# A change to a kernel

A Trainium2 kernel in raw Bass. Each change is traced through the code before it is run; then its result is given, and at the end why.

## The inputs

From the reference program:

~~~python
D_MODEL = 1024
BATCH = 1
SEQ = 512
DEPTH = 2
CHUNK = 64
N_A_LAYERS = DEPTH // 2
N_B_LAYERS = DEPTH - N_A_LAYERS
SSM_EXPAND = 2
SSM_D_INNER = SSM_EXPAND * D_MODEL
SSM_HEAD_DIM = 64
SSM_HEADS = SSM_D_INNER // SSM_HEAD_DIM
SSM_GROUPS = 4
SSM_STATE = 128
SSM_CONV = 4
SSM_GN = SSM_GROUPS * SSM_STATE
SSM_CONV_DIM = SSM_D_INNER + 2 * SSM_GN
SSM_IN_DIM = SSM_D_INNER + SSM_CONV_DIM + SSM_HEADS
ATTN_HEAD_DIM = 64
ATTN_HEADS = D_MODEL // ATTN_HEAD_DIM
Q_BLOCK = 128
N_EXPERTS = 64
TOP_K = 8
N_EXPERT_GROUPS = 8
TOPK_GROUPS = 4
EXPERT_DIM = D_MODEL // 8
SHARED_DIM = EXPERT_DIM
ROUTED_SCALE = 2.5
EXPERT_BLOCK = 8
DN_ALPHA = (2.0 * DEPTH) ** 0.25
DN_BETA = (8.0 * DEPTH) ** -0.25
LN_EPS = 1e-5
RMS_EPS = 1e-5
kernel_name = "yoco_mamba2_fox_moe_deepnorm_adaln"
F32 = jnp.float32
~~~

The reference program's inputs, by name, type and shape:

~~~text
x: float32 [1, 512, 1024]
c: float32 [1, 1024]
ada_w: float32 [2, 1024, 6144]
ada_b: float32 [2, 6144]
ln1_g: float32 [2, 1024]
ln1_b: float32 [2, 1024]
ln2_g: float32 [2, 1024]
ln2_b: float32 [2, 1024]
ssm_w_in: float32 [1, 1024, 5152]
ssm_conv_w: float32 [1, 4, 3072]
ssm_conv_b: float32 [1, 3072]
ssm_dt_bias: float32 [1, 32]
ssm_a_log: float32 [1, 32]
ssm_d: float32 [1, 32]
ssm_norm_w: float32 [1, 2048]
ssm_w_out: float32 [1, 2048, 1024]
kv_ada_w: float32 [1024, 2048]
kv_ada_b: float32 [2048]
kv_w: float32 [1024, 2064]
kv_fb: float32 [16]
attn_w_q: float32 [1, 1024, 1024]
attn_w_o: float32 [1, 1024, 1024]
moe_w_router: float32 [2, 1024, 64]
moe_bias: float32 [2, 64]
moe_w1: float32 [2, 64, 1024, 128]
moe_w3: float32 [2, 64, 1024, 128]
moe_w2: float32 [2, 64, 128, 1024]
moe_ws1: float32 [2, 1024, 128]
moe_ws3: float32 [2, 1024, 128]
moe_ws2: float32 [2, 128, 1024]
~~~

## The kernel

This version passes the check below. Parts that the changes do not touch are left out, as marked.

~~~python
from contextlib import ExitStack
import concourse.bass as bass
from concourse import mybir
F32 = mybir.dt.float32
BF16 = mybir.dt.bfloat16
I32 = mybir.dt.int32
ALU = mybir.AluOpType
ACT = mybir.ActivationFunctionType
AX = mybir.AxisListType.X
P = 128
D = 1024
S = 512
T = S // P
KC = D // P
DI = 2048
HEADS = 32
HD = 64
GROUPS = 4
NST = 128
GH = HEADS // GROUPS
GW = GH * HD
GN = GROUPS * NST
CONV = 4
XBC = DI + 2 * GN
XT = DI // P
CT = XBC // P
AH = 16
E = 64
EG = 8
EPG = E // EG
TOPG = 4
TOPK = 8
F = D // 8
ROUTED_SCALE = 2.5
ALPHA = 4.0 ** 0.25
EPS = 1e-5
ASCALE = HD ** -0.5
BIG = 1.0e30
# ... lines 39 to 45 stand in the diff
          attn_w_q, attn_w_o, moe_w_router, moe_bias, moe_w1, moe_w3, moe_w2, moe_ws1, moe_ws3,
          moe_ws2, out):
    ctx = ExitStack()
    with ctx:
        def sb(name, shape, dt=F32):
            return ctx.enter_context(nc.sbuf_tensor(name, shape, dt))
        def sem(name):
            return ctx.enter_context(nc.semaphore(name))
        KB = 256
        arena = sb("arena", [P, 191 * KB])
        def view(kb, *dims):
            n = 1
            for d in dims:
                n *= d
            v = arena[:, int(kb * KB):int(kb * KB) + n]
            names = "abcd"[:len(dims)]
            if len(dims) == 1:
                return v
            return v.rearrange(f"p ({' '.join(names)}) -> p {' '.join(names)}",
                               **dict(zip(names[1:], dims[1:])))
        X = view(0, T, D)
        HT = view(16, KC, S)
        ring = [view(143 + 16 * r, KC, 512) for r in range(RING)]
        exp_w = [view(95 + 12 * r, 3, 1024) for r in range(SLOTS)]
        xbcT = view(32, CT, S)
        zs = view(80, T, DI)
        ada_dve = view(120, KC, 512)
        ada_pool = [view(80 + 16 * i, KC, 512) for i in range(2)]
        ada_acc = [view(116 + 2 * i, 512) for i in range(2)]
        conv_acc = [view(112 + 2 * i, S) for i in range(2)]
# ... lines 76 to 82 left out
        CBm = [view(137 + 0.5 * i, P) for i in range(2)]
        state = view(16, GROUPS, GW)
        yg = [view(24 + 2 * i, GW) for i in range(2)]
        yoff = [view(28 + 2 * i, GW) for i in range(2)]
        kT = [view(32, KC, S), view(96, KC, S)]
        vtok = view(48, T, D)
        qT = [view(64, KC, S), view(120, KC, S)]
        otok = view(80, T, D)
        causal = view(112, S)
        cumfT = [view(114 + 2 * i, S) for i in range(2)]
        lower = [view(175 + 2 * i, S) for i in range(3)]
        prob = [view(181 + 2 * i, S) for i in range(3)]
        probT = [view(187 + 2 * i, T, P) for i in range(2)]
        OWN_HALF = (slice(0, HD), slice(HD, P))
        OTHER_HALF = (slice(HD, P), slice(0, HD))
        ROW_K, ROW_Q = (HD, 0), (HD + 1, 1)
        g1bc = view(139, D)
        w_last = view(80, KC, 512)
        gated_y = [view(96 + 2 * n, 512) for n in range(2)]
        N = view(104, T, D)
        lnrow_mix = [view(120, D), view(124, D)]
        NARROW = E + 2 * F
        w_narrow = view(128, KC, NARROW)
        HTm = [HT, view(32, KC, S)]
        SH = view(48, T, D)
        g2bc = view(76, D)
        ws2 = view(84, D)
        aS = view(92, S)
        xg = [view(32 + 4 * i, D) for i in range(4)]
        xeT = [view(80 + 4 * i, KC, P) for i in range(2)]
# ... lines 113 to 124 stand in the diff
        gcmp = [view(71 + i, T, EG, EG) for i in range(2)]
        pos = view(72, T, E)
        def view_b(kb, *dims):
            v = view(kb, dims[0] * dims[1] // 2).bitcast(BF16)
            return v.rearrange("p (a b) -> p a b", b=dims[1])
        mask_b = view_b(73, T, E)
        onehot = [view_b(kb, T, P) for kb in (73.5, 69, 70, 71)]
        ident = sb("ident", [P, P])
        upper = sb("upper", [P, P])
        after = sb("after", [P, P])
        ones = sb("ones", [P, P])
        before_b = sb("before_b", [P, P], BF16)
        ones_b = sb("ones_b", [P, P], BF16)
        slot_no = sb("slot_no", [P, P], BF16)
        low8 = sb("low8", [P, EG, EG])
        cols = sb("cols", [P, 3, P])
        bcs = sb("bcs", [P, 240])
        condT = sb("condT", [P, KC])
        mod = sb("mod", [P, 112])
        wdt = view(139, KC, HEADS)
        ga = sb("ga", [P, T, F])
        lncol = sb("lncol", [P, 2, 4, KC])
        nbias = sb("nbias", [P, T])
        dtx = sb("dtx", [P, T, HEADS])
        dts = sb("dts", [P, T, HEADS])
        dA = sb("dA", [P, T, HEADS])
        negA = sb("negA", [P, HEADS])
        sp_all = sb("sp", [P, 4, P])
        sp = [sp_all[:, i, :] for i in range(4)]
# ... lines 154 to 170 left out
        gk = sb("gk", [P, T, TOPK])
# ... lines 172 to 186 left out
        rows_dram = nc.dram_tensor("h2_rows", [S, D], F32, kind="Internal").ap()
        mod_dram = nc.dram_tensor("mod_rows", [112, P], F32, kind="Internal").ap()
        part_dram = nc.dram_tensor("expert_rows", [S * TOPK, D], F32, kind="Internal").ap()
# ... lines 190 to 199 left out
        filled = [sem(f"filled{b}") for b in range(8)]
        drained = [sem(f"drained{b}") for b in range(8)]
        ring_in = [sem(f"ring_in{r}") for r in range(RING)]
# ... lines 203 to 239 left out
        last_in = sem("last_in")
        narrow_in = sem("narrow_in")
        ws2_in = sem("ws2_in")
        sig_ready = sem("sig_ready")
        bc_ready = sem("bc_ready")
        res_ready = sem("res_ready")
        sd_ready = sem("sd_ready")
        var_ready = sem("var_ready")
        lnrow_in = sem("lnrow_in")
        ln_scaled = sem("ln_scaled")
        x_scaled = sem("x_scaled")
        base_ready = sem("base_ready")
        x_ready = sem("x_ready")
        h2_out = sem("h2_out")
        mask_ready = sem("mask_ready")
        onehot_ready = sem("onehot_ready")
        dest_ready = sem("dest_ready")
        table_ready = sem("table_ready")
        most_ready = sem("most_ready")
        more = [{name: sem(f"more_{name}{l}") for name in (
            "onehot", "dest", "idx", "rows", "turned", "moved", "weights", "up", "silu", "gated", "down", "yrow",
            "sent", "step", "carried", "over_in", "over_step", "over_added")} for l in range(2)]
        idx_ready = sem("idx_ready")
        xg_in = [sem(f"xg_in{i}") for i in range(4)]
        y_out = [sem(f"y_out{i}") for i in range(YROWS)]
        s1_ready = sem("s1_ready")
        part_in = [sem(f"part_in{i}") for i in range(TOPK - 1)]
        last_part_in = [sem(f"last_part_in{t}") for t in range(T)]
        part_added = sem("part_added")
        zero_ready = sem("zero_ready")
        zeros_out = sem("zeros_out")
        gates_ready = sem("gates_ready")
        gdiag_ready = sem("gdiag_ready")
        q_zeros = sem("q_zeros")
        cumf_rows = sem("cumf_rows")
        prob_ready = sem("prob_ready")
        logf_ready = sem("logf_ready")
        out_done = sem("out_done")
        MARK = {}
        def until_sent(eng, l, i):
            for b in range(YROWS):
                if i >= b:
                    eng.wait_ge(y_out[b], 16 * ((i - b) // YROWS + 1) + 16 * (E // YROWS) * l)
        def in_order(v):
            return v.rearrange("p (q k) -> p q k", k=KC)
        def by_chunk(v):
            return v.rearrange("p (k q) -> p q k", k=KC)
        def until_filled(eng, key):
            b, n = MARK[key]
            eng.wait_ge(filled[b], n)
            return psum[:, b, :]
        def until_drained(eng, key):
            b, n = MARK[key]
            eng.wait_ge(drained[b], n)
        MORE = ([(0, 0, 8, 0)], [(0, 8, 32, 0), (1, 0, 16, 32), (2, 0, 10, 48)])
        MORE_UNITS = (8, 58)
        OVER = (P + 1) * P - 1
        def when_more(eng, l, blocks, over=None):
            eng.wait_ge(most_ready, l + 1)
            for stage in range(2):
                key = eng.value_load(more_keyi[0:1, stage:stage + 1])
                with eng.If(key > OVER):
                    blocks(stage)
                with eng.Else():
                    eng.nop()
            if over is not None:
# ... lines 306 to 319 left out
        for n in range(2):
            for kh in range(2):
                items.append((("w_out", n, kh), cols_of(ssm_w_out[0][D * kh:D * (kh + 1), :], 512 * n)))
# ... lines 323 to 339 left out
        for n in range(3):
            items.append((("vw", n), cols_of(kv_w, D + V_FROM[n], V_COLS[n])))
# ... lines 342 to 365 left out
        def _(pe):
# ... lines 367 to 373 left out
            def fill(ins, b, key):
                ins.then_inc(filled[b], 1)
                MARK[key] = (b, uses[b])
            def take(key):
# ... lines 378 to 383 left out
                pe.wait_ge(ring_in[i % RING], 16 * sum(LOADS.get(items[v][0], 1) for v in range(i % RING, i + 1, RING)))
                return ring[i % RING], ("item", i)
# ... lines 386 to 472 left out
            def scan_a(q):
                ch, g = divmod(q, GROUPS)
# ... lines 475 to 494 left out
            def scan_b(q):
                ch, g = divmod(q, GROUPS)
# ... lines 497 to 579 left out
            def experts(l):
                def turn_gated(tiles):
                    for t in tiles:
                        until_drained(pe, ("narrow", l, t))
                    ps = claim(2)
                    for t in tiles:
                        mm = pe.transpose(ps[:, tok(t)], ga[:, t, :], ident[:, :])
                    fill(mm, 2, ("aT", l, tiles[0]))
# ... lines 588 to 621 left out
                base = list(uses)
                ebase = E * l
                def rows_in(g, u):
                    i = SLOTS * g + u
                    pe.wait_ge(xg_in[u % 4], 16 * (2 * g + u // 4 + 1 + ebase // 4))
                    for half in range(2):
                        b = 4 * half
                        pe.wait_ge(drained[b], base[b] + i)
# ... lines 630 to 632 left out
                        mm.then_inc(filled[b], 1)
                def up(g, u, last=False):
                    i = SLOTS * g + u
                    pe.wait_ge(exp_in[u], 48 * (g + 1 + l * (E // SLOTS)))
                    pe.wait_ge(drained[0], base[0] + i + 1)
                    pe.wait_ge(drained[4], base[4] + i + 1)
                    for n in range(2):
                        b = 1 + 4 * n + u % 2
                        pe.wait_ge(drained[b], base[b] + 4 * g + u // 2)
# ... lines 642 to 653 left out
                        mm.then_inc(filled[b], 1)
                def down(g, u):
                    i = SLOTS * g + u
                    b = 5 + u % 2
                    pe.wait_ge(drained[b], base[b] + 4 * g + u // 2 + 1)
                    for n in range(2):
                        b = 3 + 4 * n
                        pe.wait_ge(drained[b], base[b] + i)
                        mm = pe.matmul(psum[:, b, :], aT[u % 2], exp_w[u][:, 2, 512 * n:512 * n + 512],
                                       start=True, stop=True)
                        mm.then_inc(filled[b], 1)
# ... lines 665 to 679 left out
                def more_blocks(stage):
                    done = more[l]
                    if stage == 0:
                        for b in range(8):
                            n = E if b in (0, 4, 3, 7) else E // 2
                            pe.wait_ge(drained[b], base[b] + n)
# ... lines 686 to 699 left out
                                mm = pe.matmul(psum[:, 2 + n, 0:P], w[:, k, :], xeT[0][:, k, :],
                                               start=(k == 0), stop=(k == KC - 1))
                        mm.then_inc(done["up"], 1)
                        pe.wait_ge(done["gated"], i + 1)
                        for n in range(2):
                            mm = pe.matmul(psum[:, 4 + n, :], aT[0], exp_w[SLOTS - 1][:, 2, 512 * n:512 * n + 512], start=True, stop=True)
                        mm.then_inc(done["down"], 1)
                    for b, j0, j1, before in MORE[stage]:
                        with pe.Fori(j0, j1) as j:
                            unit(before + j)
                    pe.wait_ge(done["yrow"], 2 * MORE_UNITS[stage])
                when_more(pe, l, more_blocks)
                MARK[("loop", l)] = list(base)
                for b in (0, 4, 3, 7):
                    uses[b] += E
                for b in (1, 2, 5, 6):
                    uses[b] += E // 2
                for b in range(8):
                    claim(b)
                for k in range(DVE_ROWS, TOPK):
                    pe.wait_ge(gdiag_ready, (TOPK - DVE_ROWS) * l + k - DVE_ROWS + 1)
                    if k < TOPK - 1:
                        pe.wait_ge(part_in[k], 16 * (l + 1))
                    for t in range(T):
                        if k == TOPK - 1:
                            pe.wait_ge(last_part_in[t], 16 * (l + 1))
                        for n in range(2):
                            mm = pe.matmul(psum[:, 2 * t + n, :], gdiag[T * (k - DVE_ROWS) + t],
                                           rank[k][:, t, 512 * n:512 * n + 512],
                                           start=(k == DVE_ROWS), stop=(k == TOPK - 1))
                            if k == TOPK - 1:
                                fill(mm, 2 * t + n, ("parts", l, t, n))
            experts(0)
            def attention():
                def ready(t):
                    pe.wait_ge(x_ready, T + t + 1)
                turn("uT", X, ready)
                for t in range(T):
                    turned("uT", t)
                nb = 0
                for n in range(2):
                    w, tag = take(("kvw", n))
                    for j in range(4):
                        b = (0, 1, 2, 3)[nb % 4]
                        nb += 1
                        ps = claim(b)
                        for k in range(KC):
                            mm = pe.matmul(ps[:, :], w[:, k, P * j:P * j + P], HT[:, k, :],
                                           start=(k == 0), stop=(k == KC - 1))
                        fill(mm, b, ("kT", 4 * n + j))
                    done_item(tag, ("kT", 4 * n + 3))
                for n in range(3):
                    w, tag = take(("vw", n))
                    own = AH if n == 0 else 0
                    width = own + V_COLS[n]
                    for t in range(T):
                        b = (0, 1, 2, 3)[nb % 4]
                        nb += 1
                        ps = claim(b)
                        for k in range(KC):
                            mm = pe.matmul(ps[:, 0:width], HT[:, k, tok(t)], w[:, k, 0:width],
                                           start=(k == 0), stop=(k == KC - 1))
                        fill(mm, b, ("v", n, t))
                    done_item(tag, ("v", n, T - 1))
# ... lines 764 to 797 left out
                def scores_of(n):
                    h, i = divmod(n, T)
# ... lines 800 to 804 left out
                def turn_probs(n):
                    h, i = divmod(n, T)
# ... lines 807 to 811 left out
                def weigh(n):
                    h, i = divmod(n, T)
# ... lines 814 to 854 left out
        def _(act):
# ... lines 856 to 960 left out
            def segments(q, half):
                ch, g = divmod(q, GROUPS)
# ... lines 963 to 966 left out
            def scan_exps(q):
                ch, g = divmod(q, GROUPS)
# ... lines 969 to 980 left out
            def square(q):
                ch, g = divmod(q, GROUPS)
# ... lines 983 to 1014 left out
            def experts(l):
                def move_gated(tiles):
                    key = ("aT", l, tiles[0])
                    ps = until_filled(act, key)
                    cols_ = slice(P * tiles[0], P * tiles[-1] + P)
                    act.activation(aS[:, cols_], ps[:, cols_], ACT.Copy).then_inc(drained[MARK[key][0]], 1)
                def move_shared(t):
                    for n in range(2):
                        move(("shared", l, t, n), SH[:, t, 512 * n:512 * n + 512])
                move_gated(range(T - 1))
                for t in range(T - 1):
                    move_shared(t)
                move_gated([T - 1])
                for t in range(T):
                    act.wait_ge(x_ready, T * 2 * l + t + 1)
                    act.activation(X[:, t, :], X[:, t, :], ACT.Copy, scale=ALPHA).then_inc(x_scaled, 1)
                move_shared(T - 1)
                base = MARK[("loop", l)]
                def rows_in(g, u):
                    for half in range(2):
                        b = 4 * half
                        act.wait_ge(filled[b], base[b] + SLOTS * g + u + 1)
                        for j in range(4):
                            k = 4 * half + j
                            ins = act.activation(xeT[u % 2][:, k, :], psum[:, b, P * j:P * j + P], ACT.Identity,
                                                 scale=h_scale(l, k), bias=h_shift(l, k))
                        ins.then_inc(drained[b], 1)
                def silu(g, u):
                    b = 1 + u % 2
                    act.wait_ge(filled[b], base[b] + 4 * g + u // 2 + 1)
# ... lines 1045 to 1050 stand in the diff
                def group(g, last=False):
                    for u in range(SLOTS):
                        if not (last and u == SLOTS - 1):
                            rows_in(*((g, u + 1) if u + 1 < SLOTS else (g + 1, 0)))
                        silu(g, u)
                        if last and u > DVE_ROWS:
                            diagonal(u - 1)
                rows_in(0, 0)
                group(0)
                with act.Fori(1, NG - 1) as g:
                    group(g)
                group(NG - 1, last=True)
                def more_blocks(stage):
                    done = more[l]
                    def unit(i):
                        act.wait_ge(done["turned"], i + 1)
                        for half in range(2):
                            for j in range(4):
                                k = 4 * half + j
                                ins = act.activation(xeT[0][:, k, :], psum[:, half, P * j:P * j + P], ACT.Identity,
                                                     scale=h_scale(l, k), bias=h_shift(l, k))
                            ins.then_inc(done["moved"], 1)
                        act.wait_ge(done["up"], i + 1)
                        act.activation(s1[0], psum[:, 2, 0:P], ACT.Silu).then_inc(done["silu"], 1)
                    for b, j0, j1, before in MORE[stage]:
                        with act.Fori(j0, j1) as j:
                            unit(before + j)
                when_more(act, l, more_blocks)
                diagonal(TOPK - 1)
                for t in range(T):
                    root(2 * l + 1, t)
                    act.wait_ge(tail_bias_ready, T * l + t + 1)
                    act.activation(X[:, t, :], SH[:, t, :], ACT.Identity,
                                   scale=rstd[:, t:t + 1], bias=nbias[:, t:t + 1]).then_inc(tail_ready, 1)
            def attention():
# ... lines 1086 to 1107 left out
                def soften(n):
                    h, i = divmod(n, T)
# ... lines 1110 to 1125 left out
        def _(dve):
            steps = [0]
            def step(ins):
                ins.then_inc(dve_step, 1)
                steps[0] += 1
            def settle():
                dve.wait_ge(dve_step, steps[0])
# ... lines 1133 to 1255 left out
            def scan_a(q):
                ch, g = divmod(q, GROUPS)
# ... lines 1258 to 1276 left out
            def scan_b(q):
                ch, g = divmod(q, GROUPS)
# ... lines 1279 to 1440 left out
            def experts(l):
# ... lines 1442 to 1488 left out
                                                  ALU.add, ALU.max))
                    settle()
                    step(dve.tensor_scalar(load_expert, load_expert, P - 1, None, ALU.bitwise_and))
                    settle()
                    dve.tensor_copy(more_keyi[:, :], more_key[:, :]).then_inc(most_ready, 1)
                def gates_whole():
                    step(dve.tensor_tensor(gate[:, :, :], mask[:, :, :], scores[:, :, :], ALU.mult))
                    settle()
                    step(dve.tensor_reduce(gsum[:, :], gate[:, :, :], AX, ALU.add))
                    settle()
                    step(dve.reciprocal(gsum[:, :], gsum[:, :]))
                    settle()
                    for t in range(T):
                        ins = dve.tensor_scalar(gate[:, t, :], gate[:, t, :], gsum[:, t:t + 1], ROUTED_SCALE, ALU.mult, ALU.mult)
                    step(ins)
                    settle()
                    step(dve.scalar_tensor_tensor(gate_main[:, :, :].rearrange("p a b -> p (a b)"),
                                                  pos[:, :, :].rearrange("p a b -> p (a b)"), float(P),
                                                  gate[:, :, :].rearrange("p a b -> p (a b)"), ALU.is_lt, ALU.mult))
                    settle()
                def gates_of(k):
                    step(dve.scalar_tensor_tensor(sel[:, :, :].rearrange("p a b -> p (a b)"),
                                                  krank[:, :, :].rearrange("p a b -> p (a b)"), float(k),
                                                  gate_main[:, :, :].rearrange("p a b -> p (a b)"), ALU.is_equal, ALU.mult))
                    settle()
                    ins = dve.tensor_reduce(gk[:, :, k], sel[:, :, :], AX, ALU.add)
                    if k < DVE_ROWS:
                        step(ins)
                        settle()
# ... lines 1518 to 1538 stand in the diff
                    i = SLOTS * g + u
                    dve.wait_ge(filled[b], base[b] + 4 * g + u // 2 + 1)
                    if not last:
                        write_table(i + SLOTS, psum[:, b, :])
                    dve.wait_ge(drained[1 + u % 2], base[1 + u % 2] + 4 * g + u // 2 + 1)
                    dve.tensor_tensor(aT[u % 2], s1[u % 2], psum[:, b, 0:P], ALU.mult).then_inc(drained[b], 1)
                    if not isinstance(i, int) or i + SLOTS + 4 < E:
                        onehot_of(i + SLOTS + 4, u)
                def rows_out(g, u, first=False):
                    if not (first and u < YROWS and l == 0):
                        dve.wait_ge(y_out[u % YROWS], 16 * (2 * g + u // YROWS) + 16 * (E // YROWS) * l)
                    for half in range(2):
                        b = 3 + 4 * half
                        dve.wait_ge(filled[b], base[b] + SLOTS * g + u + 1)
                        cols_ = slice(512 * half, 512 * half + 512)
                        dve.tensor_tensor(yrow[u % YROWS][:, cols_], psum[:, b, :], g2bc[:, cols_], ALU.mult
                                          ).then_inc(drained[b], 1)
                def group(g, first=False, last=False):
                    for u in range(SLOTS):
                        if last:
                            if u == 0:
                                gates_whole()
                            if u == 1:
                                rank_loads()
# ... lines 1563 to 1575 stand in the diff
                group(NG - 2)
                group(NG - 1, last=True)
                rows_out(NG - 1, SLOTS - 1)
                def more_blocks(stage):
                    done = more[l]
                    def unit(b, j, i):
                        e = dve.value_load(load_expert[0:1, bass.ds(j, 1)], min_val=0, max_val=E - 1)
                        OWN = 3
                        def own_step(ins, n):
                            ins.then_inc(done["step"], 1)
                            dve.wait_ge(done["step"], OWN * i + n)
                        dve.tensor_copy(V1[:, :, 0:3], V[:, :, bass.ds(e, 1), :].rearrange("p t o c -> p (t o) c"))
                        own_step(dve.tensor_copy(pos1[:, :], pos[:, :, bass.ds(e, 1)].rearrange("p t o -> p (t o)")), 1)
                        own_step(dve.tensor_scalar(pos1[:, :], pos1[:, :], -float(P * (b + 1)), None, ALU.add), 2)
                        for t in range(T):
                            ins = dve.tensor_scalar(onehot[0][:, t, :], slot_no[:, :], pos1[:, t:t + 1], None, ALU.is_equal)
                        ins.then_inc(done["onehot"], 1)
                        dve.wait_ge(done["dest"], i + 1)
                        own_step(dve.tensor_reduce(destf[:, 0:1], psum[:, 6, 0:3], AX, ALU.add), 3)
                        dve.tensor_scalar(idx[0][:, 0:1], destf[:, 0:1], float(NOWHERE), None, ALU.add).then_inc(done["idx"], 1)
                        dve.wait_ge(done["idx"], 2 * i + 1)
                        dve.tensor_scalar(idx[0][:, 1:2], idx[0][:, 0:1], 3, None, ALU.logical_shift_right).then_inc(done["idx"], 1)
                        dve.wait_ge(done["silu"], i + 1)
                        dve.tensor_tensor(aT[0], s1[0], psum[:, 3, 0:P], ALU.mult).then_inc(done["gated"], 1)
                        dve.wait_ge(done["down"], i + 1)
                        for half in range(2):
                            cols_ = slice(512 * half, 512 * half + 512)
                            dve.tensor_tensor(yrow[0][:, cols_], psum[:, 4 + half, :], g2bc[:, cols_], ALU.mult
                                              ).then_inc(done["yrow"], 1)
                        dve.wait_ge(done["sent"], 16 * i + 16)
                    for b in range(YROWS):
                        dve.wait_ge(y_out[b], 16 * (E // YROWS) * (l + 1))
                    for b, j0, j1, before in MORE[stage]:
                        with dve.Fori(j0, j1) as j:
                            unit(b, j, before + j)
                def over():
                    done = more[l]
                    n = [0]
                    def own(ins):
                        ins.then_inc(done["over_step"], 1)
# ... lines 1616 to 1622 stand in the diff
                                                     krank[:, :, :].rearrange("p a b -> p (a b)"), float(k),
                                                     gate[:, :, :].rearrange("p a b -> p (a b)"), ALU.is_equal, ALU.mult))
                        own(dve.tensor_reduce(gk_over[:, :, k], sel[:, :, :], AX, ALU.add))
                    for t in range(T):
                        dve.wait_ge(done["over_in"], 16 * (t + 1))
                        for k in range(TOPK):
# ... lines 1629 to 1640 stand in the diff
                    if t == 0:
                        dve.wait_ge(lnrow_in, 32 * (k + 1))
                    dve.tensor_tensor(X[:, t, :], X[:, t, :], lnrow_moe[0], ALU.mult).then_inc(ln_scaled, 1)
                for t in range(T):
                    for n in range(2):
                        r = SH[:, t, 512 * n:512 * n + 512]
                        ps = until_filled(dve, ("parts", l, t, n))
                        dve.tensor_tensor(r, ps, r, ALU.add).then_inc(drained[MARK[("parts", l, t, n)][0]], 1)
                    for n in range(2):
                        until_drained(dve, ("parts", l, t, n))
                    statistics(k, t, SH)
                    if t:
                        scale(t - 1)
                    dve.wait_ge(sd_ready, 2 + T * k + t)
                    step(dve.reciprocal(rstd[:, t:t + 1], sd[:, t:t + 1]))
                    settle()
                    dve.tensor_scalar(nbias[:, t:t + 1], mv[:, t, 0:1], rstd[:, t:t + 1], -1.0, ALU.mult, ALU.mult
                                      ).then_inc(tail_bias_ready, 1)
                scale(T - 1)
            def attention():
                for v in (0, 1):
                    until_mod("kv", v)
                move_modulated("uT", 1, HT, MODC[("kv", 1)], MODC[("kv", 0)])
                for j in range(1, KC, 2):
                    ps = until_filled(dve, ("kT", j))
                    dve.tensor_copy(kT[0][0:HD, j, :], ps[0:HD, :])
                    dve.tensor_copy(kT[1][HD:P, j, :], ps[HD:P, :]).then_inc(drained[MARK[("kT", j)][0]], 1)
                x2 = dts[:, 0:2, :].rearrange("p a b -> p (a b)")
                for t in range(T):
                    ps = until_filled(dve, ("v", 0, t))
# ... lines 1671 to 1694 left out
                def maximum(n):
                    h, i = divmod(n, T)
# ... lines 1697 to 1703 left out
                def move_probs(n):
                    h, i = divmod(n, T)
# ... lines 1706 to 1733 left out
        def _(pool):
            steps = [0]
            def step(ins):
                ins.then_inc(pool_step, 1)
                steps[0] += 1
            def settle():
                pool.wait_ge(pool_step, steps[0])
            last_row, last_part = pool.alloc_register("last_row"), pool.alloc_register("last_part")
            pool.reg_mov(last_row, S - 1)
            pool.reg_mov(last_part, S * TOPK - 1)
# ... lines 1744 to 1750 left out
            pool.iota(slot_no[:, :], [[1, P]], base=0, channel_multiplier=0,
                      allow_small_or_imprecise_dtypes=True).then_inc(consts, 1)
            pool.iota(V[:, :, :, 0], [[0, T], [0, E]], base=0, channel_multiplier=TOPK,
                      allow_small_or_imprecise_dtypes=True).then_inc(consts, 1)
            pool.iota(V[:, :, :, 1], [[P * TOPK, T], [0, E]], base=-NOWHERE, channel_multiplier=0,
                      allow_small_or_imprecise_dtypes=True).then_inc(consts, 1)
            settle()
            pool.affine_select(out=ident[:, :], in_=ident[:, :], compare_op=ALU.not_equal, fill=1.0, base=0,
                               pattern=[[-1, P]], channel_multiplier=1).then_inc(consts, 1)
            pool.affine_select(out=upper[:, :], in_=upper[:, :], compare_op=ALU.is_ge, fill=0.0, base=0,
                               pattern=[[1, P]], channel_multiplier=-1).then_inc(consts, 1)
            pool.affine_select(out=after[:, :], in_=after[:, :], compare_op=ALU.is_gt, fill=0.0, base=0,
                               pattern=[[-1, P]], channel_multiplier=1).then_inc(consts, 1)
            pool.affine_select(out=before_b[:, :], in_=before_b[:, :], compare_op=ALU.is_gt, fill=0.0, base=0,
                               pattern=[[1, P]], channel_multiplier=-1).then_inc(consts, 1)
            pool.affine_select(out=low8[:, :, :], in_=low8[:, :, :], compare_op=ALU.is_gt, fill=0.0, base=0,
# ... lines 1767 to 1782 left out
            def scan_pool(q):
                ch, g = divmod(q, GROUPS)
# ... lines 1785 to 1822 left out
            def experts(l):
                def base_part(n):
                    t, add = divmod(n, 2)
                    if add:
                        settle()
                        pool.wait_ge(x_scaled, T * l + t + 1)
                        pool.tensor_tensor(SH[:, t, :], SH[:, t, :], X[:, t, :], ALU.add).then_inc(base_ready, 1)
                    else:
# ... lines 1831 to 1833 left out
                        step(pool.tensor_tensor(SH[:, t, :], SH[:, t, :], g2bc, ALU.mult))
                pool.wait_ge(h2_out, 16 * T * (l + 1))
                base = MARK[("loop", l)]
                def carrier(n):
                    return pool.tensor_tensor(passed[:, n:n + 1], ones[:, 0:1], ones[:, 1:2], ALU.mult)
                def fetch(g, u, first=False):
                    if not first:
                        pool.wait_ge(y_out[u % YROWS], 16 * (2 * g + u // YROWS - 1) + 16 * (E // YROWS) * l)
                    if not (first and u < 4):
                        pool.wait_ge(filled[4], base[4] + SLOTS * g + u - 3)
# ... lines 1844 to 1851 left out
                def send(g, u):
                    for b in (3, 7):
                        pool.wait_ge(drained[b], base[b] + SLOTS * g + u + 1)
                    carrier(u)
                    pool.indirect_dma_start(out=part_dram,
                                            out_offset=bass.IndirectOffsetOnAxis(ap=idx[u][:, 0:1], axis=0),
                                            in_=yrow[u % YROWS], in_offset=None,
                                            bounds_check=last_part, oob_is_err=False).then_inc(y_out[u % YROWS], 16)
# ... lines 1860 to 1899 left out
            def attention():
# ... lines 1901 to 1913 left out
                pool.affine_select(out=d, in_=d, compare_op=ALU.is_ge, fill=BIG, base=0, pattern=[[-1, P]],
# ... lines 1915 to 1920 left out
        def _(sp_):
# ... lines 1922 to 1961 left out
            def load_item(i):
                key, src = items[i]
                r = i % RING
                own = AH if key == ("vw", 0) else 0
                if own:
                    sp_.dma_start(ring[r][:, :, 0:own], cols_of(kv_w, 2 * D, AH)).then_inc(ring_in[r], 16)
                sp_.dma_start(ring[r][:, :, own:own + src.shape[-1]], src).then_inc(ring_in[r], 16)
            def stream(i):
                if i >= RING:
                    b, n = MARK[("item", i - RING)]
                    sp_.wait_ge(filled[b], n)
# ... lines 1973 to 2013 left out
            for n in range(4):
                sp_.dma_start(part_dram[D * n:D * n + D, :].rearrange("(p a) (b c) -> p (a b) c", p=P, c=512),
                              zero.unsqueeze(1).to_broadcast([P, D * D // 512 // P, 512])).then_inc(zeros_out, 16)
# ... lines 2017 to 2024 left out
            def experts(l):
                b, n = MARK[("mix", l, 1, T - 1)]
                sp_.wait_ge(filled[b], n)
# ... lines 2028 to 2031 left out
                        sp_.dma_start(exp_w[u][:, n, :].rearrange("p (k f) -> p k f", k=KC),
                                      src.rearrange("o (p k) f -> p (o k) f", k=KC)).then_inc(exp_in[u], 16)
                    src = moe_w2[l][bass.ds(i, 1), :, :] if not isinstance(i, int) else moe_w2[l][i:i + 1, :, :]
                    sp_.dma_start(exp_w[u][:, 2, :], src.rearrange("o f d -> f (o d)")).then_inc(exp_in[u], 16)
                base = MARK[("loop", l)]
                for u in range(4, SLOTS):
                    fetch(u, u)
                sp_.wait_ge(x_ready, T * (2 * l + 1))
                sp_.wait_ge(h2_out, 16 * T * (l + 1))
                until_filled(sp_, ("narrow", l, T - 1))
                for u in range(4):
                    fetch(u, u)
                with sp_.Fori(1, NG) as g:
                    for u in range(SLOTS):
                        sp_.wait_ge(filled[7], base[7] + SLOTS * g + u - SLOTS + 1)
                        fetch(SLOTS * g + u, u)
                def more_blocks(stage):
                    done = more[l]
                    def unit(j, i):
                        e = sp_.value_load(load_expert[0:1, bass.ds(j, 1)], min_val=0, max_val=E - 1)
                        sp_.wait_ge(done["onehot"], i + 1)
                        for n, w in enumerate((moe_w1, moe_w3)):
                            sp_.dma_start(exp_w[SLOTS - 1][:, n, :].rearrange("p (k f) -> p k f", k=KC),
                                          w[l][bass.ds(e, 1), :, :].rearrange("o (p k) f -> p (o k) f", k=KC)
                                          ).then_inc(done["weights"], 16)
                        sp_.dma_start(exp_w[SLOTS - 1][:, 2, :], moe_w2[l][bass.ds(e, 1), :, :].rearrange("o f d -> f (o d)")
                                      ).then_inc(done["weights"], 16)
                    for b, j0, j1, before in MORE[stage]:
                        with sp_.Fori(j0, j1) as j:
                            unit(j, before + j)
# ... lines 2062 to 2067 stand in the diff
                        sp_.dma_start(part_over, part_dram.rearrange("(t p k) d -> t p k d", p=P, k=TOPK)[t]
                                      ).then_inc(done["over_in"], 16)
                    sp_.wait_ge(done["over_added"], T)
                rows_of = part_dram.rearrange("(t p k) d -> k p t d", p=P, k=TOPK)
                for k in range(TOPK - 1):
                    until_sent(sp_, l, E - TOPK + k)
                    if k == 0:
                        sp_.wait_ge(base_ready, T * (l + 1))
                    before = [i for i in range(k) if RANK_HOME[i] == RANK_HOME[k]]
                    if before:
                        sp_.wait_ge(part_added, DVE_ROWS * l + before[-1] + 1)
                    sp_.dma_start(rank[k], rows_of[k]).then_inc(part_in[k], 16)
                when_more(sp_, l, more_blocks, over)
                until_sent(sp_, l, E - 1)
                for t in range(T):
                    sp_.dma_start(rank[TOPK - 1][:, t, :], rows_of[TOPK - 1, :, t, :]).then_inc(last_part_in[t], 16)
                ln_rows(2 * l + 1, lnrow_moe, ln2_g[l], ln2_b[l])
            until_filled(sp_, ("yd", NQ - 1))
            experts(0)
            for i in range(n_items0, n_items1):
                if i < n_items0 + RING:
                    load_item(i)
                else:
                    stream(i)
                if items[i][0] == ("wo", 0):
                    until_drained(sp_, "cumfT")
                    sp_.wait_ge(q_zeros, 10)
                    for h in range(AH):
                        par, j = h % 2, h // 2
                        sp_.dma_start(kT[par][ROW_K[par]:ROW_K[par] + 1, j, :], cumfT[0][h:h + 1, :]).then_inc(cumf_rows, 16)
                        sp_.dma_start(qT[par][ROW_Q[par]:ROW_Q[par] + 1, j, :], cumfT[1][h:h + 1, :]).then_inc(cumf_rows, 16)
            mod_row("g1", GATE1, 1, g1bc)
            until_filled(sp_, ("mix", 1, 0, 0))
            before_experts(1)
            experts(1)
            for t in range(T):
                sp_.wait_ge(x_ready, T * 3 + t + 1)
                sp_.dma_start(out[0, TILES[t], :], X[:, t, :]).then_inc(out_done, 16)
            sp_.wait_ge(out_done, 16 * T)
_INS = ["x", "c", "ada_w", "ada_b", "ln1_g", "ln1_b", "ln2_g", "ln2_b", "ssm_w_in", "ssm_conv_w", "ssm_conv_b",
        "ssm_dt_bias", "ssm_a_log", "ssm_d", "ssm_norm_w", "ssm_w_out", "kv_ada_w", "kv_ada_b", "kv_w", "kv_fb",
        "attn_w_q", "attn_w_o", "moe_w_router", "moe_bias", "moe_w1", "moe_w3", "moe_w2", "moe_ws1", "moe_ws3",
        "moe_ws2"]
_OUTS = [((1, 512, 1024), "float32")]
def kernel(**inputs):
    import numpy as _np
    import concourse.bacc as _bacc
    from concourse import mybir as _mybir
    from concourse.bass_utils import run_bass_kernel_spmd as _run
    nc = _bacc.Bacc("TRN2", target_bir_lowering=False, num_devices=1)
    arrays, args = {}, []
    for name in _INS:
        a = _np.ascontiguousarray(inputs[name])
        arrays[f"in_{name}_dram"] = a
# ... lines 2122 to 2129 left out
~~~

## The check

Each version is built for the chip and then run in the instruction-level simulator with its race detector on. The run must end, and the outputs must be finite and agree with the reference within bounds. A version can fail by a data race, a semaphore race, a deadlock, NaN or inf, wrong values, a read of memory that it has not written, or a refusal by the build. The simulator fills memory that was never written with NaN and refuses most reads of bytes that still belong to an earlier tile.

## Change 1, to the kernel above

~~~diff
--- before.py
+++ after.py
@@ -39,7 +39,7 @@
 RING = 3
 SLOTS = 8
 YROWS = 4
-DVE_ROWS = 5
+DVE_ROWS = 3
 NOWHERE = 2 * S * TOPK
 def trunk(nc, x, c, ada_w, ada_b, ln1_g, ln1_b, ln2_g, ln2_b, ssm_w_in, ssm_conv_w, ssm_conv_b,
           ssm_dt_bias, ssm_a_log, ssm_d, ssm_norm_w, ssm_w_out, kv_ada_w, kv_ada_b, kv_w, kv_fb,
@@ -113,12 +113,12 @@
         s1 = [view(88 + 0.5 * i, P) for i in range(2)]
         aT = [view(89 + 0.5 * i, P) for i in range(2)]
         yrow = [view(16 + 4 * i, D) for i in range(YROWS)]
-        RANK_HOME = (0, 95, 111, 127, 0, 95, 111, 32)
+        RANK_HOME = (0, 95, 111, 127, 0, 143, 159, 32)
         rank = [view(kb, T, D) for kb in RANK_HOME]
-        gdiag = [view(kb + 0.5 * i, P) for kb in (92, 69) for i in range(6)]
+        gdiag = [view(kb + 0.5 * i, P) for kb, n in ((92, 6), (69, 6), (90.5, 3), (73, 1), (175, 4)) for i in range(n)]
         gate_main = view(64, T, E)
         zero = view(141, 512)
-        part_over = view(143, TOPK, D)
+        part_over = view(95, TOPK, D)
         lnrow_moe = [view(80, D), view(84, D)]
         scores, sel, mask, gate, krank = (view(64 + i, T, E) for i in range(5))
         top8 = view(70, T * EG, 8)
@@ -1045,6 +1045,8 @@
                     act.activation(s1[u % 2], psum[:, b, 0:P], ACT.Silu).then_inc(drained[b], 1)
                 def diagonal(k):
                     act.wait_ge(gates_ready, (TOPK - DVE_ROWS) * l + k - DVE_ROWS + 1)
+                    if k == TOPK - 1:
+                        act.wait_ge(filled[7], base[7] + E - 1)
                     for t in range(T):
                         ins = act.activation(gdiag[T * (k - DVE_ROWS) + t], ident[:, :], ACT.Copy, scale=gk[:, t, k:k + 1])
                     ins.then_inc(gdiag_ready, 1)
@@ -1518,21 +1520,21 @@
                     else:
                         ins.then_inc(gates_ready, 1)
                         dve.wait_ge(gates_ready, (TOPK - DVE_ROWS) * l + k - DVE_ROWS + 1)
-                def add_rows(k, tiles):
-                    if tiles[0] == 0:
+                def add_row(n):
+                    k, t = divmod(n, T)
+                    if t == 0:
                         settle()
                         dve.wait_ge(part_in[k], 16 * (l + 1))
                         if k == 0:
                             dve.wait_ge(base_ready, T * (l + 1))
                         else:
                             dve.wait_ge(part_added, DVE_ROWS * l + k)
-                    for t in tiles:
-                        ins = dve.scalar_tensor_tensor(SH[:, t, :], rank[k][:, t, :], gk[:, t, k:k + 1], SH[:, t, :],
-                                                       ALU.mult, ALU.add)
-                        if t < T - 1:
-                            step(ins)
-                        else:
-                            ins.then_inc(part_added, 1)
+                    ins = dve.scalar_tensor_tensor(SH[:, t, :], rank[k][:, t, :], gk[:, t, k:k + 1], SH[:, t, :],
+                                                   ALU.mult, ALU.add)
+                    if t < T - 1:
+                        step(ins)
+                    else:
+                        ins.then_inc(part_added, 1)
                 base = MARK[("loop", l)]
                 def glu(g, u, last=False):
                     b = 5 + u % 2
@@ -1563,13 +1565,13 @@
                             gates_of(u)
                         glu(g, u, last)
                         if last and u >= SLOTS // 2:
-                            add_rows(u - SLOTS // 2, range(2))
+                            add_row(2 * u - SLOTS)
                         if u:
                             rows_out(g, u - 1, first)
                         elif not first:
                             rows_out(g - 1, SLOTS - 1)
                         if last and u >= SLOTS // 2:
-                            add_rows(u - SLOTS // 2, range(2, T))
+                            add_row(2 * u - SLOTS + 1)
                 group(0, first=True)
                 with dve.Fori(1, NG - 2) as g:
                     group(g)
@@ -1616,7 +1618,6 @@
                         n[0] += 1
                         dve.wait_ge(done["over_step"], n[0])
                     dve.wait_ge(base_ready, T * (l + 1))
-                    dve.wait_ge(part_added, DVE_ROWS * l + DVE_ROWS - 1)
                     own(dve.tensor_tensor(gate[:, :, :], gate[:, :, :], gate_main[:, :, :], ALU.subtract))
                     for k in range(TOPK):
                         own(dve.scalar_tensor_tensor(sel[:, :, :].rearrange("p a b -> p (a b)"),
@@ -1629,12 +1630,11 @@
                             own(dve.scalar_tensor_tensor(SH[:, t, :], part_over[:, k, :], gk_over[:, t, k:k + 1],
                                                          SH[:, t, :], ALU.mult, ALU.add))
                         dve.tensor_copy(pos1[:, t:t + 1], gk_over[:, t, 0:1]).then_inc(done["over_added"], 1)
-                settle()
+                for n in range(SLOTS, T * DVE_ROWS):
+                    add_row(n)
+                settle()
+                dve.wait_ge(part_added, DVE_ROWS * (l + 1))
                 when_more(dve, l, more_blocks, over)
-                for k in range(SLOTS // 2, DVE_ROWS):
-                    add_rows(k, range(T))
-                settle()
-                dve.wait_ge(part_added, DVE_ROWS * (l + 1))
                 k = 2 * l + 1
                 def scale(t):
                     dve.wait_ge(tail_ready, T * l + t + 1)
@@ -2062,6 +2062,7 @@
                     sp_.wait_ge(done["sent"], 16 * MORE_UNITS[stage])
                 def over():
                     done = more[l]
+                    sp_.wait_ge(part_added, DVE_ROWS * (l + 1))
                     for t in range(T):
                         if t:
                             sp_.wait_ge(done["over_added"], t)
~~~

### Trace

1. The diff, hunk by hunk.
   - `DVE_ROWS` goes from 5 to 3. It sets the counts on `part_added`, `gates_ready` and `gdiag_ready`.
   - `RANK_HOME[5]` and `[6]` move from 95 and 111 to 143 and 159. `gdiag` grows from 12 to 20 blocks, adding 90.5, 73 and 175. `part_over` moves from 143 to 95.
   - `diagonal(TOPK - 1)` gains a wait on `filled[7]`.
   - `add_rows(k, tiles)` becomes `add_row(n)`, with n = 4k + t.
   - The last group calls `add_row(2 * u - SLOTS)` and the next n.
   - `over` on Vector loses its `part_added` wait. The remaining rows and the full `part_added` wait move ahead of `when_more`.
   - `over` on Sync gains a `part_added` wait.

2. Row counts. For u = 4..7 the calls are n = 0,1; 2,3; 4,5; 6,7. The tail `range(SLOTS, T * DVE_ROWS)` is 8..11. That makes 12 adds, with k = 0..2 and t = 0..3 each once. `part_added` rises by one at t = 3, so by 3 per layer. The wait for k = 1 is 3l+1 and for k = 2 is 3l+2; the final wait is 3(l+1). All are reachable, and `settle()` at t = 0 together with the `part_added` wait orders the reuse of `SH`.

3. Gate counts. `gates_of(u)` runs for each u of the last group. k = 3..7 increments `gates_ready` five times, matching `(TOPK - DVE_ROWS) * l + k - DVE_ROWS + 1`. Scalar's `if last and u > DVE_ROWS` gives `diagonal(3)` to `diagonal(6)` at u = 4..7, and `diagonal(7)` follows `when_more`. TensorE waits for `gdiag_ready` 5l+1 to 5l+5. Five increments meet five waits.

4. Can the new order deadlock? `add_row(0)` at u = 4 needs `part_in[0]`, hence expert 56 sent. Its `rows_out` ran at u = 1. `add_row(4)` at u = 6 needs expert 57, whose `rows_out` ran at u = 2. `add_row(8)` needs `part_in[2]`, which Sync issues before its own `when_more`. The rank 4 load waits for `part_added` 3l+1, given by n = 3 at u = 5. Sync's `over` waits for 3(l+1), which Vector reaches before entering `when_more`. No cycle appears.

5. `gdiag` blocks. Six at 92..95, six at 69..72, three at 90.5..92, one at 73..73.5 and four at 175..177 total 20 = 4 × 5. Blocks 6..11 overlie `onehot[1..3]`. `onehot_of` makes its last table (63) at i = 51, and `write_table(i + SLOTS)` takes its last result at i = 55. `diagonal(4)` runs in the last group after Scalar has waited for that group's TensorE fills, so the reads are past. The additional blocks use `onehot[0]` at 73.5, outside these. Block 15 covers `mask_b`, whose readers are left out. Nothing printed conflicts.

6. Blocks 16..19 lie in `exp_w[6]`, at 167..179. The new wait is `filled[7] >= base + 63`. Unit 62 (slot 6) supplies increment 63 on its second down product, so `exp_w[6]` has been read fully. Additional blocks use only `exp_w[7]` at 179..191. The write itself is ordered after the expert reads.

7. Rank loads against expert weights. Rank 5 at 143..159 covers `exp_w[4]` and part of `exp_w[5]`, and its load follows `until_sent` for expert 61. Rank 6 at 159..175 covers slots 5 and 6 and follows expert 62. Rank 4 shares 0..16 with rank 0 and waits for its addition. These loads enter safely.

8. `part_over` is now 95..127, the bytes of ranks 1 and 2. Both are Vector rows, finished when `part_added` reaches 3(l+1), and Sync waits for exactly that. The removed Vector wait is covered by the stronger one before `when_more`.

9. Who next writes 143..177, where TensorE now reads? `ring = [view(143 + 16 * r, KC, 512) ...]` gives 143..159, 159..175 and 175..191. `ring[0]` is rank 5 exactly, `ring[1]` is rank 6 exactly, and `ring[2]` includes the diagonals of k = 7. Right after `experts(0)`, Sync runs `if i < n_items0 + RING: load_item(i)`. The printed `load_item` waits for nothing: it issues `sp_.dma_start(ring[r][...])`. Three such loads cover all three rings.

10. Is there an indirect order between those writes and TensorE's reads? Before them Sync waits in `until_sent(sp_, l, E - 1)`, meaning expert 63's row has been sent, and in `when_more`. Sync then issues the rank 7 loads without waiting for them, and calls `ln_rows`. TensorE reads ranks 5 and 6 in the `for k in range(DVE_ROWS, TOPK)` loop, after claiming all banks. Its k = 7 products cannot start before `last_part_in`, so they wait for DMAs that Sync has merely issued. No printed Sync wait names `parts` or any increment following these products. The Trainium skill's DMA page says that nothing orders DMAs across the 16 engines and that a completion semaphore is the ordering available; queue position after the rank 7 loads therefore protects nothing.

11. Was this so before? Ranks 5 and 6 ended at 127 and the diagonals at 95, below the ring. `part_over` was in the ring region but closed by `sp_.wait_ge(done["over_added"], T)`. The old layout left nothing live at 143 or above, so the wait-free `load_item` was right then. The body of `ln_rows` is left out. Its call passes row buffers at 80..88, which gives no visible cause to wait for the products.

12. Layer 1 has no ring load after `experts(1)`, so the conflict belongs to the end of layer 0. The attention weights written over rank 5, rank 6 or the k = 7 diagonals could also spoil sums, but the unordered access comes first.

13. Weighing: counts, the new `filled[7]` wait and the `over` move hold. The fault expected first is a DMA write into `ring[0..2]` unordered with TensorE's reads of `rank[5]`, `rank[6]` and `gdiag[16..19]`. The race detector should report it; only an unseen wait in `ln_rows` could prevent it.

Verdict before the run: it fails with a data race (chance of passing: 8 in 100).

### Result

The version failed with a data race.

~~~text
RaceCondition: Single-core race (core 0)
WRITE(arena) without proper synchronization with prior op WRITE(arena) which is Activation instruction #1021, but this WRITE is only synchronized with Activation instructions through #1016. The current op is SDMA packets on HWDGE queue of SP (qSPDynamicHW) engines 0,1,2,3,4,5,6,7,8,9,10,11,12,13,14,15 (#304 on engine 0).
Prior Instruction I-7500 : ACT Activation wait:S[filled7]>=82 out=[dt.float32@arena_set+44800:[[48896, 128], [1, 128]]] in=[dt.float32@ident_set:[[128, 128], [1, 128]], 0, dt.float32@gk_set+7:[[32, 128], [1, 1]], 0] func=ActivationFunctionType.Copy 
Current Instruction I-15102 :  SP DMACopy out=[dt.float32@arena_set+44800:[[48896, 128], [512, 8], [1, 512]]] in=[dt.float32@in_kv_w_dram_set:[[2064, 128], [264192, 8], [1, 512]]] queue=qSPDynamicHW mode=Copy oob_is_err=True cce_op=AluOpType.bypass single_packet=False ant_dge_precooked=True  update:S[ring_in2]+=16
~~~

## Trying a fix

Steps 9 and 10 found it. The `kv_w` load updating `ring_in2` starts at 44800 = 175 × 256, which is `gdiag[16]`, written by Activation I-7500 in `diagonal(7)`. Sync needs the last `parts` product before all three ring loads, covering ranks 5 and 6 too.

~~~diff
--- before.py
+++ after.py
@@ -2086,4 +2086,5 @@
             until_filled(sp_, ("yd", NQ - 1))
             experts(0)
+            until_filled(sp_, ("parts", 0, T - 1, 1))
             for i in range(n_items0, n_items1):
                 if i < n_items0 + RING:
~~~

The last `parts` product follows every TensorE read of ranks 5 and 6 and, through `gdiag_ready`, Scalar's writes of the diagonals. Its inputs come from DMAs that Sync issues earlier, so no cycle appears. Later increments of `filled[7]` stay in TensorE order. The remaining risk is a second conflict at 73, 90.5..92 or 95..127, where some views and readers are left out. Chance of passing: 85 in 100.

The patched version passed the check.

The run confirms that one wait before the loop closes the reported pair without deadlock; the patched version was not run on a chip. It cures the fault. Taken alone, `ring[0]` and `ring[1]` need only the last k = 5 and k = 6 products. But the reported load reads `kv_w` from its first column, so it is likely the item `("kvw", 0)`, which TensorE takes first in `attention` (the order of the items rests on left-out lines). Sync would then issue the load into `ring[2]` first, and the other two would stand behind its wait in any case.

## Why change 1 failed

The deciding rule comes from the code and the message: a DMA that reuses bytes that another engine wrote or read needs a wait, direct or through a chain, and for `i < n_items0 + RING` Sync calls `load_item(i)`, which has none. Before the change the diagonals and ranks 5 and 6 lay below the ring. A chip would be exposed too (not run): the Trainium skill's architecture page says that the engines synchronize only through semaphores, so weights could overwrite a diagonal before its product.

The trace in hindsight. The forecast was right, and steps 9 and 10 decided it. Step 13 expected the load against TensorE's reads; the pair reported is the load against Activation's write of those diagonals. The doubt over `ln_rows` is settled: nothing there ordered this pair. The conflict of ranks 5 and 6 with `ring[0]` and `ring[1]` was not reported; the patched version's wait covers it as well. Block 15 and `mask_b` rested on left-out lines; the patched version keeps that address and passed.

To carry over. When a buffer moves into bytes that a later phase refills, check that the first refill is ordered, directly or through a chain of waits, after the moved buffer's last writer and last reader; the first trips of a ring often carry no wait.
